# A change to a kernel

A Trainium2 kernel in raw Bass. Each change is traced through the code before it is run; then its result is given, and at the end why.

## The inputs

From the reference program:

~~~python
D_MODEL = 1024
BATCH = 1
SEQ = 128
DEPTH = 1
DEC_BATCH = 1
DEC_SEQ = 512
PAST_LEN = 128
GRID_W = 64
HEAD_DIM = 64
N_HEADS = 8
N_KV_HEADS = 2
ATTN_W = N_HEADS * HEAD_DIM
KV_W = N_KV_HEADS * HEAD_DIM
D_CONV = D_MODEL // 2
MIX_W = ATTN_W + D_CONV
IN_W = ATTN_W + 2 * KV_W + 2 * D_CONV
CONV_WIDTH = 31
CONV_PAD = CONV_WIDTH // 2
Q_BLOCK = 128
ROPE_THETA = 10000.0
ROPE_AXIS_DIM = HEAD_DIM // 2
N_EXPERTS = 16
CAPACITY_FACTOR = 2
D_FF_EXPERT = 1024
EPS = 1e-6
kernel_name = "hybrid_dit_gqa_conformer_ecmoe_step"
_drawn_inputs = setup_inputs
def setup_inputs(seed: int = 0) -> dict:
    key = jax.random.key(seed)
    ks = jax.random.split(key, 24)
    f32 = jnp.float32
    nrm = lambda k, s, sc: jax.random.normal(k, s, f32) * sc
    gain = lambda k, s: 1.0 + 0.05 * jax.random.normal(k, s, f32)
    return {
        "x_prompt": nrm(ks[0], (BATCH, SEQ, D_MODEL), 1.0),
        "x_sample": nrm(ks[1], (DEC_BATCH, DEC_SEQ, D_MODEL), 1.0),
        "c": nrm(ks[2], (DEC_BATCH, D_MODEL), 1.0),
        "c_ctx": nrm(ks[3], (D_MODEL,), 1.0),
        "cache_k": nrm(ks[4], (DEC_BATCH, DEPTH, PAST_LEN, N_KV_HEADS, HEAD_DIM), 1.0),
        "cache_v": nrm(ks[5], (DEC_BATCH, DEPTH, PAST_LEN, N_KV_HEADS, HEAD_DIM), 1.0),
        "w_mod": nrm(ks[6], (DEPTH, D_MODEL, 6 * D_MODEL), 0.5 * D_MODEL ** -0.5),
        "b_mod": nrm(ks[7], (DEPTH, 6 * D_MODEL), 0.01),
        "g_pre_mix": gain(ks[8], (DEPTH, D_MODEL)),
        "g_post_mix": gain(ks[9], (DEPTH, D_MODEL)),
        "g_pre_ffn": gain(ks[10], (DEPTH, D_MODEL)),
        "g_post_ffn": gain(ks[11], (DEPTH, D_MODEL)),
        "w_in": nrm(ks[12], (DEPTH, D_MODEL, IN_W), D_MODEL ** -0.5),
        "q_norm": gain(ks[13], (DEPTH, HEAD_DIM)),
        "k_norm": gain(ks[14], (DEPTH, HEAD_DIM)),
        "conv_w": nrm(ks[15], (DEPTH, CONV_WIDTH, D_CONV), CONV_WIDTH ** -0.5),
        "conv_b": nrm(ks[16], (DEPTH, D_CONV), 0.01),
        "conv_ln_g": gain(ks[17], (DEPTH, D_CONV)),
        "conv_ln_b": nrm(ks[18], (DEPTH, D_CONV), 0.01),
        "w_out": nrm(ks[19], (DEPTH, MIX_W, D_MODEL), MIX_W ** -0.5),
        "w_router": nrm(ks[20], (DEPTH, D_MODEL, N_EXPERTS), D_MODEL ** -0.5),
        "w_gate": nrm(ks[21], (DEPTH, N_EXPERTS, D_MODEL, D_FF_EXPERT), D_MODEL ** -0.5),
        "w_up": nrm(ks[22], (DEPTH, N_EXPERTS, D_MODEL, D_FF_EXPERT), D_MODEL ** -0.5),
        "w_down": nrm(ks[23], (DEPTH, N_EXPERTS, D_FF_EXPERT, D_MODEL), D_FF_EXPERT ** -0.5),
    }
def setup_inputs(seed=0):
    import zlib
    import numpy as np
    out = dict(_drawn_inputs(seed))
    spreads = {}
    factors = {'g_post_ffn': 3.901, 'q_norm': 8.0, 'conv_b': 2.798, 'conv_ln_b': 2.85}
    for name, (base, spread) in spreads.items():
        noise = np.random.default_rng([zlib.crc32(name.encode()), seed]).standard_normal(out[name].shape)
        drawn = base * np.exp(spread * noise) if base else spread * noise
        out[name] = __import__('jax').numpy.asarray(drawn.astype(out[name].dtype))
    for name, factor in factors.items():
        out[name] = (out[name] * factor).astype(out[name].dtype)
    return out
~~~

## The kernel

This version passes the check below. Parts that the changes do not touch are left out, as marked.

~~~python
import numpy as np
import concourse.bass as bass
import concourse.mybir as mybir
P = 128
D = 1024
KC = D // P
NLAT, NCTX = 512, 128
NTOK = NLAT + NCTX
LT = NLAT // P
NT = NTOK // P
HD, NH, NKV = 64, 8, 2
AW, KVW, DC = NH * HD, NKV * HD, 512
CC = DC // P
TAPS, PAD = 31, 15
NE, F = 16, 1024
CL, CP = 2 * NLAT // NE, 2 * NCTX // NE
CS = CL + CP
EPS = 1e-6
PRODS = 3
HALF = 512
MOD_CHUNKS = 6 * KC
RING = 8
# ... lines 23 to 28 stand in the diff
TILES = [4, 0, 1, 2, 3]
SCAT0 = 16 * NT
def tok(i):
    return slice(i * P, (i + 1) * P)
def ycols(i):
    return slice(CTX_Y, CTX_Y + P) if i == LT else slice(i * P, (i + 1) * P)
def build(nc, a, outs):
    F32, U32 = mybir.dt.float32, mybir.dt.uint32
    ALU, ACT, AX = mybir.AluOpType, mybir.ActivationFunctionType, mybir.AxisListType
    def sb(name, shape, dt=F32):
        return nc.alloc_sbuf_tensor(name, shape, dt)
    def sem(name):
        return nc.alloc_semaphore(name)
    ring = sb("ring", [P, RING, KC * HALF])
    scratch = ring[:, PRE:RING, :].rearrange("p s n -> p (s n)")
    xn = scratch[:, 0:NT * D].rearrange("p (t d) -> p t d", d=D)
    xjunk = scratch[:, NT * D:(NT + 1) * D]
# ... lines 46 to 48 left out
    prob = scratch[:, at:at + 2 * NTOK].rearrange("p (b n) -> p b n", n=NTOK); at += 2 * NTOK
    probT = scratch[:, at:at + 4 * NTOK].rearrange("p (b n) -> p b n", n=NTOK); at += 2 * NTOK
# ... lines 51 to 90 left out
    nmax = sb("nmax", [P, NT * NH])
    rsum = sb("rsum", [P, NT * NH])
    rinv = sb("rinv", [P, NT, NH])
    rt_max = sb("rt_max", [P, NT])
    rt_sum = sb("rt_sum", [P, NT])
    rt_inv = sb("rt_inv", [P, NT])
    rt_exp = sb("rt_exp", [P, 2, NE])
    aff = sb("aff", [P, 2, NE])
# ... lines 99 to 107 stand in the diff
    modrow_b = rows[:, :, 0:HALF]
    cos = rows[:, 0, 0:NT * HD].rearrange("p (t d) -> p t d", d=HD)
    sin = rows[:, 0, NT * HD:2 * NT * HD].rearrange("p (t d) -> p t d", d=HD)
    gain = rows[:, 1, 0:NTOK]
    kcache = rows[:, 0, 640:640 + KVW]
    prow = rows[:, 0, 768:768 + P]
    cw_rows = rows[:, 0, 896:896 + P]
    pick2 = rows[0:2, 1, 640:640 + 2 * P].rearrange("p (g n) -> p g n", n=P)
    wra = cond[:].rearrange("p k n -> p (k n)").rearrange("p (g k e) -> p g k e", g=2, e=NE)
# ... lines 117 to 133 stand in the diff
    PROWS = PCND + 2 * KC
    table = nc.dram_tensor("norm_rows", [NTOK, D], F32).ap()
    accum = nc.dram_tensor("expert_sum", [NTOK, D], F32).ap()
    y_prompt, y_sample, new_k, new_v = outs
    x_rows = [a["x_sample"][0, tok(i), :] for i in range(LT)] + [a["x_prompt"][0]]
    y_rows = [y_sample[0, tok(i), :] for i in range(LT)] + [y_prompt[0]]
    w_mod, w_in, w_out = a["w_mod"][0], a["w_in"][0], a["w_out"][0]
    def cols(w, c0, n):
        return w[:, c0:c0 + n].rearrange("(k p) n -> p k n", p=P)
    GT0 = AW + 2 * KVW + DC
    pre_units = ([cols(w_mod, n * HALF, HALF) for n in range(4)]
                 + [cols(w_in, GT0, DC), cols(w_in, AW + 2 * KVW, DC)]
                 + [cols(w_in, AW, 2 * KVW), cols(w_in, 0, AW)]
                 + [cols(w_mod, n * HALF, HALF) for n in range(4, 12)]
                 + [cols(w_out, n * HALF, HALF) for n in range(2)])
    U_GT, U_A, U_KV, U_Q, U_MOD, U_WO = 4, 5, 6, 7, 8, 16
# ... lines 150 to 156 stand in the diff
    x_in = [sem(f"x_in{i}") for i in range(NT)]
    params_in, cw_in, tab_in, wr_in, kc_in, vc_in = (
        sem(n) for n in ("params_in", "cw_in", "tab_in", "wr_in", "kc_in", "vc_in"))
    ident_in = sem("ident_in")
    consts = sem("consts")
    pT, pcols = sem("pT"), sem("pcols")
    cond_tanh, cond_ok = sem("cond_tanh"), sem("cond_ok")
    mod_mm, mod_ok, mod_raw = sem("mod_mm"), sem("mod_ok"), sem("mod_raw")
    ss_ok, rs_ok, xn_ok = sem("ss_ok"), sem("rs_ok"), sem("xn_ok")
    xT_mm, hT_act, hT_dve = sem("xT_mm"), sem("hT_act"), sem("hT_dve")
    glu_mm, gt_ok, glu_ok, pads = sem("glu_mm"), sem("gt_ok"), sem("glu_ok"), sem("pads")
    prod_ok, add_ok, modrow_ok, modrow_mm = sem("prod_ok"), sem("add_ok"), sem("modrow_ok"), sem("modrow_mm")
    rowsum_ok, rep_ok, rinvT_mm, rinvT_ok = sem("rowsum_ok"), sem("rep_ok"), sem("rinvT_mm"), sem("rinvT_ok")
    ln_ms, ln_rsT, wra_ok, shr_mm, shr_ok, rb_mm, rb_ok = (
        sem(n) for n in ("ln_ms", "ln_rsT", "wra_ok", "shr_mm", "shr_ok", "rb_mm", "rb_ok"))
    small_in = sem("small_in")
    conv_dve, conv_pool, pool_step = sem("conv_dve"), sem("conv_pool"), sem("pool_step")
    qkv_mm, qkv_cp, qk_sq, qk_ss, qk_rs, rope_ok = (
        sem(n) for n in ("qkv_mm", "qkv_cp", "qk_sq", "qk_ss", "qk_rs", "rope_ok"))
    gain_ok = sem("gain_ok")
    qkT_mm, qkT_cp = sem("qkT_mm"), sem("qkT_cp")
    g_mm, g_ok = sem("g_mm"), sem("g_ok")
    s_mm, max_ok, exp_ok, t_mm, pt_dve, pt_act, pv_mm = (
        sem(n) for n in ("s_mm", "max_ok", "exp_ok", "t_mm", "pt_dve", "pt_act", "pv_mm"))
    o_norm, ot_mm, ot_ok = sem("o_norm"), sem("ot_mm"), sem("ot_ok")
    ln_mm, ln_cen, ln_sq_ok, ln_rs_ok, ln_yn, ln_th, conv_ok = (
        sem(n) for n in ("ln_mm", "ln_cen", "ln_sq_ok", "ln_rs_ok", "ln_yn", "ln_th", "conv_ok"))
    out_mm, oss_ok, ors_ok, x1_ok, xss_ok, xrs_ok, xn2_ok = (
        sem(n) for n in ("out_mm", "oss_ok", "ors_ok", "x1_ok", "xss_ok", "xrs_ok", "xn2_ok"))
    table_in = [sem("table_in0"), sem("table_in1")]
    x2T_mm, h2_act, h2_dve, rt_mm, rt_mx, rt_ex, aff_ok, affT_mm, affT_ok = (
        sem(n) for n in ("x2T_mm", "h2_act", "h2_dve", "rt_mm", "rt_mx", "rt_ex", "aff_ok", "affT_mm", "affT_ok"))
    top_ok, topT_mm, slots_ok, picked = sem("top_ok"), sem("topT_mm"), sem("slots_ok"), sem("picked")
# ... lines 190 to 195 stand in the diff
    fin_in = [sem(f"fin_in{i}") for i in range(NT)]
    fss_ok, frs_ok, fin_ok, y_done, kv_done = (
        sem(n) for n in ("fss_ok", "frs_ok", "fin_ok", "y_done", "kv_done"))
    act_step, dve_step, zero_ok = sem("act_step"), sem("dve_step"), sem("zero_ok")
    def stepper(eng, s):
        count = [0]
        def step(ins):
            count[0] += 1
            ins.then_inc(s, 1)
            eng.wait_ge(s, count[0])
        return step
    heads = [(t, i, h) for t, i in enumerate(TILES) for h in range(NH)]
# ... lines 208 to 217 left out
    s_buf = {st: 2 * (k % 2) for k, st in enumerate(stages)}
# ... lines 219 to 222 left out
    def _(sp):
        sp.dma_start(prow[PCND:PCND + KC, :], a["c"][0].rearrange("(c p) -> c p", p=P)).then_inc(params_in, 16)
        sp.dma_start(prow[PCND + KC:PROWS, :], a["c_ctx"].rearrange("(c p) -> c p", p=P)).then_inc(params_in, 16)
        for r, name, n in ((PB_MOD, "b_mod", MOD_CHUNKS), (PG, "g_pre_mix", KC), (PG + KC, "g_post_mix", KC)):
            sp.dma_start(prow[r:r + n, :], a[name][0].rearrange("(c p) -> c p", p=P)).then_inc(params_in, 16)
        for n, src in enumerate(pre_units):
            if n == 2:
                for i in range(NT):
                    sp.dma_start(x[:, i, :], x_rows[i]).then_inc(x_in[i], 16)
# ... lines 232 to 248 stand in the diff
            sp.dma_start(fin[:, i, :], accum[tok(i), :]).then_inc(fin_in[i], 16)
        for i in range(NT):
            sp.wait_ge(fin_ok, i + 1)
            sp.dma_start(y_rows[i], fin[:, i, :]).then_inc(y_done, 16)
        sp.wait_ge(y_done, 16 * NT)
    @block.gpsimd
    def _(pool):
        step = stepper(pool, pool_step)
# ... lines 257 to 264 left out
        def root(n, src, dst, scale, ready, value, done):
            pool.wait_ge(ready, value)
            tmp = ms[:, n[0]:n[1]]
            step(nc.gpsimd.tensor_scalar(tmp, src, scale, EPS, ALU.mult, ALU.add))
            nc.gpsimd.tensor_tensor(dst, tmp, nhalf[:].to_broadcast([P, n[1] - n[0]]), ALU.pow).then_inc(done, 1)
# ... lines 270 to 277 left out
        def conv(n):
            for k in range(taps[0], min(TAPS, taps[0] + n)):
# ... lines 280 to 282 left out
                nc.gpsimd.tensor_tensor(y[:, CC - 1, :], y[:, CC - 1, :], taps_out[:, k % PRODS, :], ALU.add).then_inc(add_ok, 1)
# ... lines 284 to 293 left out
        pool.sem_inc(conv_pool, 1)
        for t in range(NT):
            if t == 3:
                pool.wait_ge(ln_ms, 1)
                nc.gpsimd.tensor_tensor(ln_rs[:], ln_m[:], nhalf[:].to_broadcast([P, NT]), ALU.pow).then_inc(ln_rs_ok, 1)
# ... lines 299 to 303 left out
            nc.gpsimd.tensor_copy(rinv_rep.rearrange("p (h d) -> p h d", d=HD),
                                  rinv[:, t, :].unsqueeze(2).to_broadcast([P, NH, HD])).then_inc(rep_ok, 1)
        for t in range(NT):
            for n, ready, done in ((NT + t, oss_ok, ors_ok), (2 * NT + t, xss_ok, xrs_ok)):
                pool.wait_ge(ready, 2 * (t + 1))
                step(nc.gpsimd.tensor_scalar(ms[:, n:n + 1], ss[:, n:n + 1], EPS, ss2[:, n:n + 1], ALU.add, ALU.add))
                nc.gpsimd.tensor_tensor(rs[:, n:n + 1], ms[:, n:n + 1], nhalf[:], ALU.pow).then_inc(done, 1)
        def gather(q, value, gvalue, first):
            pool.wait_ge(picked, value)
            if not first:
                pool.wait_ge(xgT_mm, gvalue)
            pool.sem_inc(pool_turn, 1)
            nc.gpsimd.indirect_dma_start(
                out=xg[0:CS, q % 2, :], out_offset=None, in_=table,
                in_offset=bass.IndirectOffsetOnAxis(ap=idx_of[q][:, :1], axis=0)).then_inc(gathered[q % 2], 16)
        pool.wait_ge(table_in[0], 16 * 3)
        pool.wait_ge(table_in[1], 16 * 2)
        gather(0, 1, 0, True)
        gather(1, 2, 0, True)
        def group(b, last):
            for q in range(GROUP):
                e = b * GROUP + q
# ... lines 326 to 332 stand in the diff
                    out=accum, out_offset=bass.IndirectOffsetOnAxis(ap=idx_of[q][:, :1], axis=0),
                    in_=ys[:, q % 2, :], in_offset=None, compute_op=ALU.add).then_inc(scattered, 16)
        with pool.Fori(0, NE // GROUP - 1) as b:
            group(b, False)
        group(NE // GROUP - 1, True)
        for i in range(NT):
            n = 3 * NT + i
            pool.wait_ge(fss_ok, i + 1)
            nc.gpsimd.tensor_scalar(ms[:, n:n + 1], ss[:, n:n + 1], 1.0 / D, EPS, ALU.mult, ALU.add).then_inc(pool_fin, 1)
# ... lines 342 to 344 left out
    def _(act):
        step = stepper(act, act_step)
# ... lines 347 to 357 left out
        for h in range(NH + NKV):
            src = a["q_norm" if h < NH else "k_norm"]
            act.dma_start(gain[:, h * HD:(h + 1) * HD], src[0:1, :].to_broadcast([P, HD])).then_inc(tab_in, 16)
        act.dma_start(wr[:], a["w_router"][0].rearrange("(k p) e -> p k e", p=P)).then_inc(wr_in, 16)
        act.wait_ge(pcols, 1)
        nc.scalar.activation(cond_t[:], pcol[:, PCND:PROWS], ACT.Tanh, scale=0.5).then_inc(cond_tanh, 1)
        for i in range(NT):
            act.wait_ge(x_in[i], 16)
            step(nc.scalar.activation(xjunk, x[:, i, :], ACT.Square, accum_out=ss[:, i:i + 1]))
            act.sem_inc(ss_ok, 1)
        def mod_rows(m, bank, dst):
# ... lines 369 to 371 left out
            nc.scalar.activation(dst[:, m % 2, :], ps[:, bank, :], ACT.Copy).then_inc(modrow_ok, 1)
# ... lines 373 to 376 left out
        for c in range(0, KC, 2):
            act.wait_ge(xT_mm, c + 1)
            nc.scalar.activation(big[:, c, 0:NLAT], ps[:, 4 + c % 4, :], ACT.Identity,
                                 scale=a1[:, c, 0:1], bias=mod[:, c, 0:1]).then_inc(hT_act, 1)
        act.wait_ge(xT_mm, KC + 1)
        for c in range(4):
            nc.scalar.activation(big[:, c, NLAT:NTOK], ps[:, 0, c * P:(c + 1) * P], ACT.Identity,
                                 scale=a1[:, c, 1:2], bias=mod[:, c, 1:2]).then_inc(hT_act, 1)
        for c in range(CC):
            act.wait_ge(glu_mm, c + 1)
            nc.scalar.activation(u[:, c, PAD:PAD + NLAT], ps[:, 4 + c, :], ACT.Tanh, scale=0.5).then_inc(gt_ok, 1)
            nc.scalar.activation(u[:, c, 2 * PAD + NLAT:CU - PAD], ps[:, c, 0:P], ACT.Tanh, scale=0.5).then_inc(gt_ok, 1)
# ... lines 389 to 392 left out
        def products(n):
            for k in range(taps[0], min(TAPS, taps[0] + n)):
# ... lines 395 to 397 left out
                else:
                    if k > PRODS:
                        act.wait_ge(add_ok, k - PRODS)
                    nc.scalar.activation(taps_out[:, k % PRODS, :], u[:, c3, k:k + CY], ACT.Copy,
                                         scale=cw[:, k, c3:c3 + 1]).then_inc(prod_ok, 1)
            taps[0] = min(TAPS, taps[0] + n)
        def copies(t):
# ... lines 405 to 411 left out
            nc.scalar.activation(qk[:, t % 2, 0:AW].rearrange("p (j g d) -> p g j d", g=2, d=HD),
                                 ps[:, 4 + t % 2, :].rearrange("p (g j d) -> p g j d", g=2, d=HD), ACT.Copy).then_inc(qkv_cp, 1)
            nc.scalar.activation(qk[:, t % 2, AW:NTOK], ps[:, 6 + t % 2, 0:KVW], ACT.Copy).then_inc(qkv_cp, 1)
            nc.scalar.activation(v[:, i if i < LT else NT, :], ps[:, 6 + t % 2, KVW:2 * KVW], ACT.Copy).then_inc(qkv_cp, 1)
# ... lines 416 to 419 left out
        def transposed(t):
            i = TILES[t]
            act.wait_ge(qkT_mm, 2 * (t + 1))
            nc.scalar.activation(qT[:, :, tok(i)], ps[:, t % 2, :].rearrange("p (j n) -> p j n", n=P), ACT.Copy).then_inc(qkT_cp, 1)
            at = NTOK if i == LT else i * P
            nc.scalar.activation(kT[:, at:at + P], ps[:, 2, 0:P], ACT.Copy).then_inc(qkT_cp, 1)
        for t in range(NT):
            products(4)
            copies(t)
            if t == 1:
                act.wait_ge(rope_ok, 1)
                act.dma_start(new_k[0, 0].rearrange("s h d -> s (h d)"), qk[:, 0, AW:NTOK]).then_inc(new_k_done, 16)
# ... lines 432 to 441 left out
        def g_out(base):
            for n in range(4):
                act.wait_ge(g_mm, base + n + 1)
                nc.scalar.activation(gtile[:, n // 2, (n % 2) * 512:(n % 2 + 1) * 512], ps[:, (4 if base == 0 else 2) + n, :],
                                     ACT.Copy).then_inc(g_ok, 1)
        act.wait_ge(modrow_mm, 8)
        g_out(0)
        def exp(n):
# ... lines 450 to 459 left out
            act.sem_inc(exp_ok, 1)
        def first_four(n):
# ... lines 462 to 467 left out
            nc.scalar.activation(probT[:, n % 4, 0:w], ps[:, 4, 0:w], ACT.Copy).then_inc(pt_act, 1)
        def sums_out(t):
# ... lines 470 to 472 left out
            nc.scalar.activation(rinvT, ps[:, 7, :], ACT.Copy).then_inc(rinvT_ok, 1)
        for n in range(NU + 4):
# ... lines 475 to 480 left out
            if n == LN_SQ_AT:
                act.wait_ge(ln_cen, 2)
                nc.scalar.activation(ln_sq[:, :, 0:NLAT], y[:, :, 0:NLAT], ACT.Square).then_inc(ln_sq_ok, 1)
                nc.scalar.activation(ln_sq[:, :, NLAT:NTOK], y[:, :, CTX_Y:CY], ACT.Square).then_inc(ln_sq_ok, 1)
            c = n - SILU_AT
            if 0 <= c < CC:
                act.wait_ge(ln_yn, 2)
                step(nc.scalar.activation(y[:, c, :], y[:, c, :], ACT.Identity, scale=lnc[:, 0, c:c + 1], bias=lnc[:, 1, c:c + 1]))
                nc.scalar.activation(ln_tanh[:, c, :], y[:, c, :], ACT.Tanh).then_inc(ln_th, 1)
# ... lines 490 to 495 left out
        def squares(t):
            for half in range(2):
                act.wait_ge(out_mm, 2 * t + half + 1)
# ... lines 499 to 504 left out
                step(nc.scalar.activation(rows[:, t % 2, half * HALF:(half + 1) * HALF], ps[:, 2 * (t % 2) + half, :],
                                          ACT.Square, scale=D ** -0.5, accum_out=dst))
                act.sem_inc(oss_ok, 1)
        def epilogue(t):
            i = TILES[t]
            n = 2 * NT + t
            for half in range(2):
                act.wait_ge(x1_ok, 2 * t + half + 1)
                dst = (ss, ss2)[half][:, n:n + 1]
                step(nc.scalar.activation(rows[:, t % 2, half * HALF:(half + 1) * HALF], x[:, i, half * HALF:(half + 1) * HALF],
                                          ACT.Square, scale=D ** -0.5, accum_out=dst))
                act.sem_inc(xss_ok, 1)
            act.wait_ge(x2T_mm, 2 * t + 1)
            nc.scalar.activation(big[:, 0:4, tok(i)], ps[:, 4, :].rearrange("p (c n) -> p c n", n=P), ACT.Copy).then_inc(h2_act, 1)
            act.wait_ge(xrs_ok, t + 1)
            nc.scalar.activation(rows[:, t % 2, :], x[:, i, :], ACT.Copy, scale=rs[:, n:n + 1]).then_inc(xn2_ok, 1)
            act.wait_ge(xn2_ok, t + 1)
            act.dma_start(table[tok(i), :], rows[:, t % 2, :]).then_inc(table_in[t % 2], 16)
            act.wait_ge(rt_mx, t + 1)
            step(nc.scalar.activation(rt_exp[:, t % 2, :], rlog[:, t % 2, :], ACT.Exp, bias=rt_max[:, t:t + 1],
                                      accum_out=rt_sum[:, t:t + 1]))
            act.sem_inc(rt_ex, 1)
        for t in range(NT):
# ... lines 528 to 546 stand in the diff
            if i >= 1:
                act.wait_ge(act_fin, i)
            nc.scalar.activation(rows[:, 0, :], fin[:, i, :], ACT.Square, accum_out=ss[:, n:n + 1]).then_inc(act_fin, 1)
            act.wait_ge(act_fin, i + 1)
            act.sem_inc(fss_ok, 1)
        act.wait_ge(kv_done, 16)
        act.wait_ge(new_k_done, 16)
    @block.tensor
    def _(pe):
        def used(ins, unit):
            ins.then_inc(units_used if unit >= NPRE - PRE else pre_used, 1)
        def wait_unit(n):
            pe.wait_ge(landed[n % PRE], 16 * (n // PRE + 1))
        def T(out, in_, k=P):
            return nc.tensor.transpose(out, in_, ident[0:k, 0:k])
        pe.wait_ge(ident_in, 16)
        pe.wait_ge(params_in, 16 * 10)
        T(ps[:, 0, 0:PROWS], prow[0:PROWS, :], PROWS).then_inc(pT, 1)
        pe.wait_ge(cw_in, 16)
        T(ps[:, 1, 0:TAPS * CC], cw_rows[0:TAPS * CC, :], TAPS * CC).then_inc(pT, 1)
        pe.wait_ge(kc_in, 16)
        T(ps[:, 3, 0:P], kcache[:]).then_inc(pT, 1)
        def modulate(n, bank):
            unit = n if n < 4 else U_MOD + n - 4
            wait_unit(unit)
# ... lines 572 to 577 left out
            pe.sem_inc(units_used if unit >= NPRE - PRE else pre_used, 1)
# ... lines 579 to 611 left out
        for m in range(2 * CC):
            unit = U_GT + m // CC
            wait_unit(unit)
# ... lines 615 to 622 left out
            if m % CC == CC - 1:
                pe.wait_ge(glu_mm, m + 1)
                pe.sem_inc(pre_used, 1)
# ... lines 626 to 666 left out
        def g_tiles(layer, bank, done):
            for n in range(4):
                g, half = n // 2, n % 2
# ... lines 670 to 733 left out
        def after(what):
# ... lines 735 to 788 left out
        def out_project(t):
# ... lines 790 to 794 left out
            for n in range(2):
                if t >= 2:
                    pe.wait_ge(x1_ok, 2 * (t - 2) + n + 1)
                unit = U_WO + n
                wait_unit(unit)
# ... lines 800 to 806 left out
                if t == NT - 1:
                    pe.wait_ge(out_mm, 2 * t + n + 1)
                    pe.sem_inc(units_used, 1 + n * (RING - PRE))
        def route(t):
            i = TILES[t]
            g = 1 if i == LT else 0
            for half in range(2):
                pe.wait_ge(x1_ok, 2 * t + half + 1)
                if t >= 1:
                    pe.wait_ge(h2_act if half == 0 else h2_dve, t)
# ... lines 817 to 826 left out
            for k in range(KC):
# ... lines 828 to 831 left out
                ins = nc.tensor.matmul(ps[:, 6, 0:NE], big[:, k, tok(i)], wra[:, g, k, :], start=(k == 0), stop=(k == KC - 1))
            ins.then_inc(rt_mm, 1)
        def transpose_aff(t):
# ... lines 835 to 839 left out
            T(ps[0:NE, 7, 0:P], aff[:, t % 2, :]).then_inc(affT_mm, 1)
# ... lines 841 to 843 left out
                route(t - 1)
                if t >= 2:
                    transpose_aff(t - 2)
        route(NT - 1)
        transpose_aff(NT - 2)
        transpose_aff(NT - 1)
        pe.wait_ge(h2_act, NT)
# ... lines 851 to 895 stand in the diff
    @block.vector
    def _(dve):
        V = nc.vector
        step = stepper(dve, dve_step)
        dve.wait_ge(pT, 1)
        V.tensor_copy(pcol[:, 0:PROWS], ps[:, 0, 0:PROWS]).then_inc(pcols, 1)
        dve.wait_ge(pT, 2)
        V.tensor_scalar(cw[:].rearrange("p t c -> p (t c)"), ps[:, 1, 0:TAPS * CC], 0.5, None, ALU.mult).then_inc(pcols, 1)
        dve.wait_ge(pT, 3)
        V.tensor_copy(kT[:, NLAT:NTOK], ps[:, 3, 0:P]).then_inc(pcols, 1)
        dve.wait_ge(pcols, 3)
        step(V.tensor_scalar(lnc[:, 0, :], pcol[:, PLG:PLG + CC], 0.5, None, ALU.mult))
        step(V.tensor_scalar(lnc[:, 1, :], pcol[:, PLB:PLB + CC], 0.5, None, ALU.mult))
        dve.sem_inc(pcols, 1)
        dve.wait_ge(cond_tanh, 1)
        step(V.scalar_tensor_tensor(cond_s[:], cond_t[:], 1.0, pcol[:, PCND:PROWS], ALU.add, ALU.mult))
        dve.wait_ge(consts, 2)
        V.tensor_scalar(cond[:, :, 0:2].rearrange("p k g -> p g k"), cond_s[:].rearrange("p (g k) -> p g k", g=2), 0.5, None,
                        ALU.mult).then_inc(cond_ok, 1)
        for i in range(NT):
            dve.wait_ge(rs_ok, i + 1)
            V.tensor_scalar(xn[:, i, :], x[:, i, :], rs[:, i:i + 1], None, ALU.mult).then_inc(xn_ok, 1)
# ... lines 918 to 922 left out
        dve.sem_inc(mod_ok, 1)
        dve.wait_ge(scattered, SCAT0)
        for c in range(1, KC, 2):
            dve.wait_ge(xT_mm, c + 1)
            V.tensor_scalar(big[:, c, 0:NLAT], ps[:, 4 + c % 4, :], a1[:, c, 0:1], mod[:, c, 0:1],
                            ALU.mult, ALU.add).then_inc(hT_dve, 1)
        dve.wait_ge(xT_mm, KC + 1)
        for c in range(4, KC):
            V.tensor_scalar(big[:, c, NLAT:NTOK], ps[:, 2, (c - 4) * P:(c - 3) * P], a1[:, c, 1:2], mod[:, c, 1:2],
                            ALU.mult, ALU.add).then_inc(hT_dve, 1)
        dve.wait_ge(tab_in, 16 * 12)
        step(V.tensor_scalar(gain[:, 0:AW], gain[:, 0:AW], HD ** -0.5, None, ALU.mult))
        for c in range(CC):
            dve.wait_ge(glu_mm, CC + c + 1)
            dve.wait_ge(gt_ok, 2 * (c + 1))
            for lo, hi, bank in ((PAD, PAD + NLAT, 4 + c), (2 * PAD + NLAT, CU - PAD, c)):
                V.scalar_tensor_tensor(u[:, c, lo:hi], u[:, c, lo:hi], 1.0, ps[:, bank, 0:hi - lo],
                                       ALU.add, ALU.mult).then_inc(glu_ok, 1)
# ... lines 941 to 944 left out
        def conv(n):
            for k in range(taps[0], min(TAPS, taps[0] + n)):
                for c in range(CC - 1):
                    if k == 0:
                        V.tensor_scalar(y[:, c, :], u[:, c, 0:CY], cw[:, 0, c:c + 1], pcol[:, PCB + c:PCB + c + 1],
                                        ALU.mult, ALU.add).then_inc(conv_dve_step, 1)
                    else:
                        dve.wait_ge(conv_dve_step, (CC - 1) * (k - 1) + c + 1)
                        V.scalar_tensor_tensor(y[:, c, :], u[:, c, k:k + CY], cw[:, k, c:c + 1], y[:, c, :],
                                               ALU.mult, ALU.add).then_inc(conv_dve_step, 1)
# ... lines 955 to 957 left out
        for t in range(NT):
            i = TILES[t]
            dve.wait_ge(qk_sq, t + 1)
            V.tensor_reduce(hss[:, t % 2, :], qk2.rearrange("p (h d) -> p h d", d=HD), AX.X, ALU.add).then_inc(qk_ss, 1)
# ... lines 962 to 970 left out
            for s in range(2):
                tab = sn[:, s].unsqueeze(1).to_broadcast([P, NHH, 2, 16])
                V.tensor_tensor(part[:, s], pair[:, 1 - s], tab, ALU.mult).then_inc(rope_half, 1)
# ... lines 974 to 976 left out
            V.tensor_tensor(cur, cur, rope_a, ALU.add).then_inc(rope_ok, 1)
# ... lines 978 to 980 left out
        dve.sem_inc(mod_ok, 1)
        dve.wait_ge(shr_mm, 1)
        V.tensor_copy(sh_rows[:], ps[0:2, 3, 64:64 + NE]).then_inc(shr_ok, 1)
        dve.wait_ge(rb_mm, 1)
        V.tensor_copy(rbias[:].rearrange("p g e -> p (g e)"), ps[:, 3, 128:128 + 2 * NE]).then_inc(rb_ok, 1)
# ... lines 986 to 1006 left out
        def between(what):
            s = s_buf[what]
            if what.startswith("mod"):
                m = int(what[3:])
                dve.wait_ge(modrow_mm, m + 1)
                V.tensor_tensor(mod[:, 4 * m:4 * m + 4, :], ps[:, s + 1, 0:8].rearrange("p (c n) -> p c n", n=2),
                                both(pcol[:, 4 * m:4 * m + 4]), ALU.add).then_inc(mod_raw, 1)
            elif what == "mean":
                dve.wait_ge(ln_mm, 1)
                V.tensor_tensor(y[:, :, 0:NLAT], y[:, :, 0:NLAT],
                                ps[:, s, :].unsqueeze(1).to_broadcast([P, CC, NLAT]), ALU.subtract).then_inc(ln_cen, 1)
                V.tensor_tensor(y[:, :, CTX_Y:CY], y[:, :, CTX_Y:CY],
                                ps[:, s + 1, 0:P].unsqueeze(1).to_broadcast([P, CC, NCTX]), ALU.subtract).then_inc(ln_cen, 1)
            elif what == "var":
                dve.wait_ge(ln_mm, 2)
                V.tensor_scalar(ln_m[:], ps[:, s, 0:NT], EPS, None, ALU.add).then_inc(ln_ms, 1)
            else:
                dve.wait_ge(ln_mm, 3)
                V.tensor_tensor(y[:, :, 0:NLAT], y[:, :, 0:NLAT],
                                ps[:, s, :].unsqueeze(1).to_broadcast([P, CC, NLAT]), ALU.mult).then_inc(ln_yn, 1)
                V.tensor_tensor(y[:, :, CTX_Y:CY], y[:, :, CTX_Y:CY],
                                ps[:, s + 1, 0:P].unsqueeze(1).to_broadcast([P, CC, NCTX]), ALU.mult).then_inc(ln_yn, 1)
        head_max(0)
        for n in range(NU + 3):
# ... lines 1031 to 1034 left out
            if n + 1 == CONV_AT[-1] + 1:
                conv(TAPS)
                dve.wait_ge(conv_dve_step, (CC - 1) * TAPS)
                dve.sem_inc(conv_dve, 1)
# ... lines 1039 to 1042 left out
            if n + 1 == GATE_AT:
                dve.wait_ge(ln_th, CC)
                V.scalar_tensor_tensor(y[:], ln_tanh, 1.0, y[:], ALU.add, ALU.mult).then_inc(conv_ok, 1)
# ... lines 1046 to 1051 left out
            if n == 17:
# ... lines 1053 to 1057 left out
                dve.sem_inc(wra_ok, 1)
        def epilogue(t):
# ... lines 1060 to 1064 left out
            for half in range(2):
                cs = slice(half * HALF, (half + 1) * HALF)
                step(V.scalar_tensor_tensor(rows[:, t % 2, cs], ps[:, 2 * (t % 2) + half, :], rs[:, NT + t:NT + t + 1],
                                            gtile[:, g, cs], ALU.mult, ALU.mult))
                V.tensor_tensor(x[:, i, cs], x[:, i, cs], rows[:, t % 2, cs], ALU.add).then_inc(x1_ok, 1)
        def h2(t):
# ... lines 1071 to 1085 left out
            V.tensor_scalar(aff[:, t % 2, :], rt_exp[:, t % 2, :], rt_inv[:, t:t + 1], None, ALU.mult).then_inc(aff_ok, 1)
        def aff_out(t):
            dve.wait_ge(affT_mm, t + 1)
            V.tensor_copy(affT[:, tok(TILES[t])], ps[0:NE, 7, 0:P]).then_inc(affT_ok, 1)
        def top(cols_, at, rounds, tiles):
            dve.wait_ge(affT_ok, tiles)
            w = affT[:, cols_]
            for r in range(rounds):
                o = slice(at + 8 * r, at + 8 * r + 8)
                step(V.max(topv[:, o], w))
                step(V.max_index(topi[:, o], topv[:, o], w))
                if r < rounds - 1:
                    step(V.match_replace(w, topv[:, o], w, -1.0))
        for t in range(NT):
            epilogue(t)
            h2(t)
            if t >= 1:
                aff_out(t - 1)
            if t == 2:
# ... lines 1105 to 1110 stand in the diff
        top(slice(0, NLAT), 0, CL // 8, NT)
# ... lines 1112 to 1156 stand in the diff
        for i in range(NT):
            n = 3 * NT + i
            dve.wait_ge(frs_ok, i + 1)
            V.scalar_tensor_tensor(fin[:, i, :], fin[:, i, :], rs[:, n:n + 1], gtile[:, 1 if i == LT else 0, :],
                                   ALU.mult, ALU.mult).then_inc(fin_mul, 1)
            dve.wait_ge(fin_mul, i + 1)
            V.tensor_tensor(fin[:, i, :], fin[:, i, :], x[:, i, :], ALU.add).then_inc(fin_ok, 1)
    block.__exit__(None, None, None)
_INS = ['x_prompt', 'x_sample', 'c', 'c_ctx', 'cache_k', 'cache_v', 'w_mod', 'b_mod', 'g_pre_mix', 'g_post_mix',
        'g_pre_ffn', 'g_post_ffn', 'w_in', 'q_norm', 'k_norm', 'conv_w', 'conv_b', 'conv_ln_g', 'conv_ln_b',
        'w_out', 'w_router', 'w_gate', 'w_up', 'w_down']
_OUTS = [(1, NCTX, D), (1, NLAT, D), (1, 1, NCTX, NKV, HD), (1, 1, NCTX, NKV, HD)]
def _constants():
    grid, half = 64, HD // 4
    freqs = (np.float32(10000.0) ** (-np.arange(half, dtype=np.float32) / np.float32(half))).astype(np.float32)
    pos = np.arange(NLAT)
    cos, sin = np.ones((NTOK, HD), np.float32), np.zeros((NTOK, HD), np.float32)
    for axis, p in enumerate((pos // grid, pos % grid)):
        ang = p.astype(np.float32)[:, None] * freqs[None, :]
        at = axis * 2 * half
        cos[:NLAT, at:at + half] = cos[:NLAT, at + half:at + 2 * half] = np.cos(ang)
# ... lines 1178 to 1190 left out
    for name, value in [(n, np.ascontiguousarray(inputs[n])) for n in _INS] + list(_constants().items()):
# ... lines 1192 to 1197 left out
~~~

## The check

Each version is built for the chip and then run in the instruction-level simulator with its race detector on. The run must end, and the outputs must be finite and agree with the reference within bounds. A version can fail by a data race, a semaphore race, a deadlock, NaN or inf, wrong values, a read of memory that it has not written, or a refusal by the build. The simulator fills memory that was never written with NaN and refuses most reads of bytes that still belong to an earlier tile.

## Change 1, to the kernel above

~~~diff
--- before.py
+++ after.py
@@ -23,6 +23,10 @@
 PRE = 6
 GROUP = 4
 UNITS = 6
+QR = 32
+GS = -(-CS // QR)
+CSP = GS * QR
+QN = D // (GS + 1)
 CU = PAD + NLAT + PAD + NCTX + PAD
 CY = NLAT + PAD + NCTX
 CTX_Y = NLAT + PAD
@@ -99,9 +103,9 @@
     topv = sb("topv", [NE, CS])
     topi = sb("topi", [NE, CS], U32)
     topf = sb("topf", [NE, CS])
-    gateT = sb("gateT", [CS, NE])
+    gate3 = sb("gate3", [P, GS, NE])
     idxT = sb("idxT", [CS, NE], U32)
-    gate_of = sb("gate_of", [CS, GROUP, 1])
+    gate_of = sb("gate_of", [P, GROUP, GS])
     idx_of = [sb(f"idx_of{i}", [CS, 1], U32) for i in range(GROUP)]
     affT = kT[0:NE, 0:NTOK]
     modrow_a = gtile[:, 0, :].rearrange("p (b n) -> p b n", n=HALF)
@@ -117,17 +121,22 @@
     qT = big[:, 0:4, :]
     attnT = big[:, 4:8, :]
     flat = big[:].rearrange("p c n -> p (c n)")
-    xT = [flat[:, i * 640:(i + 1) * 640].rearrange("p (c n) -> p c n", n=CS) for i in range(2)]
-    hid = [flat[:, (2 + i) * 640:(3 + i) * 640].rearrange("p (c n) -> p c n", n=CS) for i in range(2)]
-    tanh_g = flat[:, 4 * 640:5 * 640].rearrange("p (b n) -> p b n", b=2)
-    act_g = flat[:, 5 * 640:6 * 640].rearrange("p (b n) -> p b n", b=2)
-    a2x = flat[:, 6 * 640:7 * 640].rearrange("p (c n) -> p c n", n=CS)
-    sh2x = flat[:, 7 * 640:8 * 640].rearrange("p (c n) -> p c n", n=CS)
+    BUF = KC * CSP
+    xT = [flat[:, i * BUF:(i + 1) * BUF].rearrange("p (c n) -> p c n", n=CSP) for i in range(2)]
+    hid = flat[:, 2 * BUF:3 * BUF].rearrange("p (c n) -> p c n", n=CSP)
+    tanh_g = flat[:, 3 * BUF:3 * BUF + GS * QN]
+    act_g = flat[:, 4 * BUF:4 * BUF + GS * QN]
+    a2x = flat[:, 5 * BUF:5 * BUF + KC * CS].rearrange("p (c n) -> p c n", n=CS)
+    gq = flat[0:NE, 5 * BUF + KC * CS:5 * BUF + KC * CS + GS * P].rearrange("p (r n) -> p r n", n=P)
+    assert 5 * BUF + KC * CS + GS * P <= KC * NTOK
+    sh2x = v[:].rearrange("p t n -> p (t n)")[:, 0:KC * CS].rearrange("p (c n) -> p c n", n=CS)
     xg = rows
     yflat = y[:].rearrange("p c n -> p (c n)")
     ys = yflat[0:CS, 0:2 * D].rearrange("p (b n) -> p b n", n=D)
     fin = ring[:, 0:2, :].rearrange("p s n -> p (s n)")[:, 0:NT * D].rearrange("p (t d) -> p t d", d=D)
     ps = nc.alloc_psum_tensor("ps", [P, 8, 512], F32)
+    def two(bank):
+        return ps[:, bank:bank + 2, :].rearrange("p b n -> p (b n)")[:, 0:GS * QN]
     PB_MOD, PG = 0, MOD_CHUNKS
     PCB = PG + 4 * KC
     PLG, PLB, PCND = PCB + CC, PCB + 2 * CC, PCB + 3 * CC
@@ -150,7 +159,7 @@
     NPRE = len(pre_units)
     assert NPRE % PRE == 0
     def slot(s, n=HALF):
-        return ring[:, s, 0:KC * n].rearrange("p (k n) -> p k n", n=n)
+        return ring[:, s, 0:KC * (n if n < HALF else HALF)].rearrange("p (k n) -> p k n", n=n)
     landed = [sem(f"landed{s}") for s in range(RING)]
     pre_used = sem("pre_used")
     units_used = sem("units_used")
@@ -190,6 +199,7 @@
     gathered = [sem("gathered0"), sem("gathered1")]
     xgT_mm, xTe_ok, th_ok, hid_ok, ye_act, ye_dve = (
         sem(n) for n in ("xgT_mm", "xTe_ok", "th_ok", "hid_ok", "ye_act", "ye_dve"))
+    hidT_mm, hidc_act, hidc_dve, gate_at = (sem(n) for n in ("hidT_mm", "hidc_act", "hidc_dve", "gate_at"))
     mul_ok, silu_ok, conv_dve_step, rope_half, fin_mul, pool_fin, act_fin, new_k_done, pool_turn = (
         sem(n) for n in ("mul_ok", "silu_ok", "conv_dve_step", "rope_half", "fin_mul", "pool_fin", "act_fin", "new_k_done", "pool_turn"))
     scattered = sem("scattered")
@@ -232,17 +242,26 @@
             if n >= PRE:
                 sp.wait_ge(pre_used, n - PRE + 1)
             sp.dma_start(slot(n % PRE, src.shape[2]), src).then_inc(landed[n % PRE], 16)
-        def group(b):
+        def unit(j, w, e, half):
+            src = a[w][0, e].rearrange("(h k p) n -> h p k n", p=P, h=2)[half]
+            sp.dma_start(slot(j % RING, D), src).then_inc(landed[j % RING], 16)
+        for half in range(2):
+            sp.wait_ge(units_used, half + 1)
+            unit(half, "w_gate", 0, half)
+        def group(b, last):
             for q in range(GROUP):
                 e = b * GROUP + q
-                for n, (w, half) in enumerate((("w_gate", 0), ("w_up", 0), ("w_gate", 1), ("w_up", 1),
-                                               ("w_down", 0), ("w_down", 1))):
-                    j = UNITS * q + n
-                    sp.wait_ge(units_used, b * (GROUP * UNITS) + (j + 1))
-                    src = a[w][0, e].rearrange("(k p) n -> p k n", p=P)[:, :, half * HALF:(half + 1) * HALF]
-                    sp.dma_start(slot(j % RING), src).then_inc(landed[j % RING], 16)
-        with sp.Fori(0, NE // GROUP) as b:
-            group(b)
+                n = 2 + UNITS * q
+                for w, after in (("w_up", 0), ("w_gate", 1), ("w_down", 0)):
+                    if after and last and q == GROUP - 1:
+                        continue
+                    for half in range(2):
+                        sp.wait_ge(units_used, b * (GROUP * UNITS) + (n + 1))
+                        unit(n, w, e + after, half)
+                        n += 1
+        with sp.Fori(0, NE // GROUP - 1) as b:
+            group(b, False)
+        group(NE // GROUP - 1, True)
         sp.wait_ge(scattered, SCAT0 + 16 * NE)
         sp.wait_ge(units_used, RING + UNITS * NE)
         for i in range(NT):
@@ -326,7 +345,7 @@
                 if not (last and q >= 2):
                     gather((q + 2) % GROUP, e + 3, e + 1, False)
                 pool.wait_ge(ye_act, e + 2)
-                pool.wait_ge(ye_dve, e + 2)
+                pool.wait_ge(ye_dve, e * GS + 2 * GS)
                 pool.wait_ge(scattered, e * 16 + SCAT0)
                 pool.sem_inc(pool_turn, 1)
                 nc.gpsimd.indirect_dma_start(
@@ -528,19 +547,29 @@
             squares(t)
             epilogue(t)
         g_out(4)
-        def group(b):
+        nc_tanh = lambda: nc.scalar.activation(tanh_g, two(0), ACT.Tanh, scale=0.5).then_inc(th_ok, 1)
+        act.sem_inc(ye_act, 1)
+        act.wait_ge(units_used, RING + 2)
+        nc_tanh()
+        def group(b, last):
             for q in range(GROUP):
                 e = b * GROUP + q
-                for j in range(2):
-                    act.wait_ge(units_used, e * UNITS + (RING + 2 * j + 2))
-                    act.wait_ge(hid_ok, e * 2 + (j + 1))
-                    nc.scalar.activation(tanh_g[:, j, :], ps[:, 2 + 2 * j, 0:4 * CS], ACT.Tanh, scale=0.5).then_inc(th_ok, 1)
-                act.wait_ge(units_used, e * UNITS + (RING + 5))
+                end = last and q == GROUP - 1
+                act.wait_ge(hidT_mm, e + 1)
+                hp = ps[:, 6, :].rearrange("p (b n) -> p b n", n=P)
+                nc.scalar.activation(hid[:, 0:4, :], hp[:, :, 0:CSP], ACT.Copy).then_inc(hidc_act, 1)
+                nc.scalar.activation(hid[:, 6:8, 0:2 * QR].rearrange("p h (r t) -> p r h t", r=2),
+                                     hp[:, :, CSP:P].rearrange("p (r h) t -> p r h t", r=2), ACT.Copy).then_inc(hidc_act, 1)
+                if not end:
+                    act.wait_ge(units_used, e * UNITS + (RING + 6))
+                    act.wait_ge(silu_ok, e + 1)
+                    nc_tanh()
+                act.wait_ge(units_used, e * UNITS + (RING + (6 if end else 8)))
                 act.wait_ge(scattered, e * 16 + (SCAT0 - 16))
-                nc.scalar.activation(ys[:, q % 2, 0:512], ps[0:CS, 6, :], ACT.Copy, scale=gate_of[:, q, :]).then_inc(ye_act, 1)
-        act.sem_inc(ye_act, 1)
-        with act.Fori(0, NE // GROUP) as b:
-            group(b)
+                nc.scalar.activation(ys[:, q % 2, 0:GS * QN], two(4)[0:CS, :], ACT.Copy).then_inc(ye_act, 1)
+        with act.Fori(0, NE // GROUP - 1) as b:
+            group(b, False)
+        group(NE // GROUP - 1, True)
         for i in range(NT):
             act.wait_ge(fin_in[i], 16)
             n = 3 * NT + i
@@ -851,45 +880,62 @@
         pe.wait_ge(h2_dve, NT)
         g_tiles(1, 2, g_mm)
         pe.wait_ge(top_ok, 1)
-        T(ps[0:CS, 6, 0:NE], topv[:], NE).then_inc(topT_mm, 1)
         T(ps[0:CS, 7, 0:NE], topf[:], NE).then_inc(topT_mm, 1)
+        pe.wait_ge(top_ok, 2)
+        for r in range(GS):
+            ins = T(ps[:, 6, r * NE:(r + 1) * NE], gq[:, r, :], NE)
+        ins.then_inc(topT_mm, 1)
+        def product(x_, w, half, bank):
+            out = two(bank)
+            for k in range(4):
+                c = 4 * half + k
+                for qd, g, lo, n in ((3, 0, 0, QN), (0, 0, 0, 2 * QN), (1, 1, 0, 2 * QN), (3, 1, QN, QN), (2, 2, 0, 2 * QN),
+                                     (0, 0, 2 * QN, QN), (3, 2, 2 * QN, QN), (1, 1, 2 * QN, QN), (2, 2, 2 * QN, QN)):
+                    src = w[:, k, GS * QN:D] if qd == GS else w[:, k, lo:lo + n]
+                    ins = nc.tensor.matmul(out[qd * QR:(qd + 1) * QR, lo:lo + n], x_[:, c, g * QR:(g + 1) * QR], src,
+                                           start=(c == 0 and lo % HALF == 0), stop=(c == KC - 1 and not (qd == GS and lo == 0)))
+            ins.then_inc(units_used, 1)
         def transpose_x(q, value):
             pe.wait_ge(gathered[q % 2], value)
             for c in range(KC):
-                ins = T(ps[:, c // 4, (c % 4) * CS:(c % 4 + 1) * CS], xg[0:CS, q % 2, c * P:(c + 1) * P], CS)
+                ins = T(ps[:, 6 + c // 4, (c % 4) * CS:(c % 4 + 1) * CS], xg[0:CS, q % 2, c * P:(c + 1) * P], CS)
             ins.then_inc(xgT_mm, 1)
         pe.wait_ge(g_ok, 8)
         pe.wait_ge(slots_ok, 1)
         transpose_x(0, 16)
+        pe.wait_ge(xTe_ok, 2)
+        for half in range(2):
+            pe.wait_ge(landed[half], 16 * (NPRE // PRE + 1))
+            product(xT[0], slot(half, D), half, 0)
         def group(b, last):
             for q in range(GROUP):
                 e = b * GROUP + q
                 def unit(n):
-                    j = UNITS * q + n
+                    j = 2 + UNITS * q + n
                     uses = NPRE // PRE if j % RING < PRE else 0
                     pe.wait_ge(landed[j % RING], b * (16 * GROUP * UNITS // RING) + 16 * (uses + j // RING + 1))
-                    return slot(j % RING)
-                pe.wait_ge(xTe_ok, e * 2 + 2)
+                    return slot(j % RING, D)
+                end = last and q == GROUP - 1
+                product(xT[q % 2], unit(0), 0, 2)
+                if not end:
+                    transpose_x((q + 1) % GROUP, b * (16 * GROUP // 2) + 16 * ((q + 1) // 2 + 1))
+                product(xT[q % 2], unit(1), 1, 2)
+                if not end:
+                    pe.wait_ge(xTe_ok, e * 2 + 4)
+                    pe.wait_ge(silu_ok, e + 1)
+                    product(xT[(q + 1) % 2], unit(2), 0, 0)
+                pe.wait_ge(hid_ok, e * GS + GS)
+                for m in range(2 * GS):
+                    ins = T(ps[:, 6 + m // 4, (m % 4) * P:(m % 4 + 1) * P], act_g[:, m * P:(m + 1) * P])
+                ins.then_inc(hidT_mm, 1)
+                if not end:
+                    product(xT[(q + 1) % 2], unit(3), 1, 0)
+                pe.wait_ge(hidc_act, e * 2 + 2)
+                pe.wait_ge(hidc_dve, e * 2 + 2)
+                pe.wait_ge(ye_act, e + 1)
+                pe.wait_ge(ye_dve, e * GS + GS)
                 for half in range(2):
-                    pe.wait_ge(hid_ok, e * 2 + (half + 1))
-                    for m in range(2):
-                        w = unit(2 * half + m)
-                        for f in range(4):
-                            for k in range(KC):
-                                ins = nc.tensor.matmul(ps[:, 2 + 2 * half + m, f * CS:(f + 1) * CS], w[:, k, f * P:(f + 1) * P],
-                                                       xT[q % 2][:, k, :], start=(k == 0), stop=(k == KC - 1))
-                        ins.then_inc(units_used, 1)
-                if not (last and q == GROUP - 1):
-                    transpose_x((q + 1) % GROUP, b * (16 * GROUP // 2) + 16 * ((q + 1) // 2 + 1))
-                for n in range(2):
-                    w = unit(4 + n)
-                    pe.wait_ge(ye_act if n == 0 else ye_dve, e + 1)
-                    for f in range(KC):
-                        if n == 0 and f % 4 == 0:
-                            pe.wait_ge(hid_ok, e * 2 + (3 + f // 4))
-                        ins = nc.tensor.matmul(ps[0:CS, 6 + n, :], hid[q % 2][:, f, :], w[:, f, :],
-                                               start=(f == 0), stop=(f == KC - 1))
-                    ins.then_inc(units_used, 1)
+                    product(hid, unit((2 if end else 4) + half), half, 4)
         with pe.Fori(0, NE // GROUP - 1) as b:
             group(b, False)
         group(NE // GROUP - 1, True)
@@ -1105,6 +1151,9 @@
                 top(slice(NLAT, NTOK), CL, CP // 8, 1)
         aff_out(NT - 1)
         dve.wait_ge(rt_mm, NT)
+        for buf in xT:
+            V.memset(buf[:, :, CS:CSP], 0.0)
+        V.memset(gq, 0.0)
         for dst, src in ((a2x, a2[:]), (sh2x, mod[:, 24:32, :])):
             step(V.tensor_copy(dst[:, :, 0:CL], src[:, :, 0:1].to_broadcast([P, KC, CL])))
             step(V.tensor_copy(dst[:, :, CL:CS], src[:, :, 1:2].to_broadcast([P, KC, CP])))
@@ -1112,45 +1161,68 @@
         step(V.tensor_copy(topf[:, 0:CL], topi[:, 0:CL]))
         step(V.tensor_scalar(topf[:, CL:CS], topi[:, CL:CS], float(NLAT), None, ALU.add))
         dve.sem_inc(top_ok, 1)
-        dve.wait_ge(topT_mm, 2)
-        step(V.tensor_copy(gateT[:], ps[0:CS, 6, 0:NE]))
+        step(V.tensor_copy(gq[:, :, 0:CS], topv[:].unsqueeze(1).to_broadcast([NE, GS, CS])))
+        for r in range(GS):
+            n = min(QR, CS - r * QR)
+            step(V.tensor_copy(gq[:, r, GS * QR:GS * QR + n], topv[:, r * QR:r * QR + n]))
+        dve.sem_inc(top_ok, 1)
+        dve.wait_ge(topT_mm, 1)
         step(V.tensor_copy(idxT[:], ps[0:CS, 7, 0:NE]))
-        def pick(e, q):
-            V.tensor_copy(gate_of[:, q, :], gateT[:, bass.ds(e, 1)])
+        def pick_tokens(e, q):
             V.tensor_copy(idx_of[q][:], idxT[:, bass.ds(e, 1)]).then_inc(picked, 1)
+        def pick_gates(e, q):
+            V.tensor_copy(gate_of[:, q, :].unsqueeze(2), gate3[:, :, bass.ds(e, 1)]).then_inc(gate_at, 1)
         def columns(q, value):
             dve.wait_ge(xgT_mm, value)
             for j in range(2):
-                src = ps[:, j, 0:4 * CS].rearrange("p (c n) -> p c n", n=CS)
-                V.tensor_tensor(xT[q % 2][:, 4 * j:4 * j + 4, :], src, a2x[:, 4 * j:4 * j + 4, :], ALU.mult).then_inc(mul_ok, 1)
+                src = ps[:, 6 + j, 0:4 * CS].rearrange("p (c n) -> p c n", n=CS)
+                V.tensor_tensor(xT[q % 2][:, 4 * j:4 * j + 4, 0:CS], src, a2x[:, 4 * j:4 * j + 4, :], ALU.mult).then_inc(mul_ok, 1)
             for j in range(2):
                 dve.wait_ge(mul_ok, value * 2 + (j - 1))
-                V.tensor_tensor(xT[q % 2][:, 4 * j:4 * j + 4, :], xT[q % 2][:, 4 * j:4 * j + 4, :],
+                V.tensor_tensor(xT[q % 2][:, 4 * j:4 * j + 4, 0:CS], xT[q % 2][:, 4 * j:4 * j + 4, 0:CS],
                                 sh2x[:, 4 * j:4 * j + 4, :], ALU.add).then_inc(xTe_ok, 1)
+        pick_tokens(0, 0)
+        pick_tokens(1, 1)
+        dve.wait_ge(topT_mm, 2)
+        step(V.tensor_scalar(gate3[:].rearrange("p r e -> p (r e)"), ps[:, 6, 0:GS * NE], 0.5, None, ALU.mult))
         dve.sem_inc(slots_ok, 1)
-        pick(0, 0)
-        pick(1, 1)
-        dve.sem_inc(hid_ok, 2)
-        dve.sem_inc(ye_dve, 1)
+        pick_gates(0, 0)
+        pick_gates(1, 1)
+        dve.sem_inc(ye_dve, GS)
         columns(0, 1)
+        def silu(value):
+            dve.wait_ge(th_ok, value)
+            V.scalar_tensor_tensor(act_g, tanh_g, 1.0, two(0), ALU.add, ALU.mult).then_inc(silu_ok, 1)
+        silu(1)
         def group(b, last):
             for q in range(GROUP):
                 e = b * GROUP + q
+                end = last and q == GROUP - 1
                 if not (last and q >= 2):
                     dve.wait_ge(scattered, e * 16 + (SCAT0 - 16))
-                    pick(e + 2, (q + 2) % GROUP)
-                for j in range(2):
-                    dve.wait_ge(th_ok, e * 2 + (j + 1))
-                    V.scalar_tensor_tensor(act_g[:, j, :], tanh_g[:, j, :], 1.0, ps[:, 2 + 2 * j, 0:4 * CS],
-                                           ALU.add, ALU.mult).then_inc(silu_ok, 1)
-                    dve.wait_ge(silu_ok, e * 2 + (j + 1))
-                    V.scalar_tensor_tensor(hid[q % 2][:, 4 * j:4 * j + 4, :].rearrange("p c n -> p (c n)"), act_g[:, j, :], 0.5,
-                                           ps[:, 3 + 2 * j, 0:4 * CS], ALU.mult, ALU.mult).then_inc(hid_ok, 1)
-                if not (last and q == GROUP - 1):
+                    pick_tokens(e + 2, (q + 2) % GROUP)
+                    pick_gates(e + 2, (q + 2) % GROUP)
+                if not end:
                     columns((q + 1) % GROUP, e + 2)
-                dve.wait_ge(units_used, e * UNITS + (RING + 6))
+                dve.wait_ge(units_used, e * UNITS + (RING + 4))
+                dve.wait_ge(silu_ok, e + 1)
+                dve.wait_ge(gate_at, e + 1)
+                for r in range(GS):
+                    cs = slice(r * QN, (r + 1) * QN)
+                    V.scalar_tensor_tensor(act_g[:, cs], act_g[:, cs], gate_of[:, q, r:r + 1], two(2)[:, cs],
+                                           ALU.mult, ALU.mult).then_inc(hid_ok, 1)
+                dve.wait_ge(hidT_mm, e + 1)
+                hp = ps[:, 7, 0:2 * P].rearrange("p (b n) -> p b n", n=P)
+                V.tensor_copy(hid[:, 4:6, :], hp[:, :, 0:CSP]).then_inc(hidc_dve, 1)
+                V.tensor_copy(hid[:, 6:8, 2 * QR:CSP], hp[:, :, CSP:P]).then_inc(hidc_dve, 1)
+                if not end:
+                    silu(e + 2)
+                dve.wait_ge(units_used, e * UNITS + (RING + (6 if end else 8)))
                 dve.wait_ge(scattered, e * 16 + (SCAT0 - 16))
-                V.tensor_scalar(ys[:, q % 2, 512:1024], ps[0:CS, 7, :], gate_of[:, q, :], None, ALU.mult).then_inc(ye_dve, 1)
+                for r in range(GS):
+                    n = min(QR, CS - r * QR)
+                    V.tensor_copy(ys[r * QR:r * QR + n, q % 2, GS * QN:D],
+                                  two(4)[GS * QR:GS * QR + n, r * QN:(r + 1) * QN]).then_inc(ye_dve, 1)
         with dve.Fori(0, NE // GROUP - 1) as b:
             group(b, False)
         group(NE // GROUP - 1, True)
~~~

### Trace

1. The hunks.
- Constants: CS=80, QR=32, GS=3, CSP=96, QN=256.
- `gateT` becomes `gate3` [P,3,16]; `gate_of` becomes [P,4,3].
- `flat` is recut with BUF=768: xT 0..1536, hid 1536..2304, tanh_g 2304..3072, act_g 3072..3840, a2x 3840..4480, gq 4480..4864 (limit 5120). `sh2x` moves into `v`. `two(bank)` is 768 columns across two banks.
- `slot` views a unit as [4,1024].
- New semaphores hidT_mm, hidc_act, hidc_dve, gate_at.
- SP: order becomes gate0, then up(e), gate(e+1), down(e).
- Pool: the ye_dve wait is scaled by GS.
- ACT: one tanh on banks 0-1, hid copies from bank 6, ys from banks 4-5.
- PE: `product` on column tiles; transposes into banks 6-7.
- DVE: memsets, gq, gates folded into act_g, hid copies from bank 7, ys tail from bank 4-5 quadrant 3.

2. Ring counts. units_used is 8 before the experts (six pre units, the last adding 1+2). gate0 brings it to 10. Per expert: up 11,12, next gate 13,14, down 15,16 for e=0, matching `RING + 4`, `RING + 6`, `RING + 8`. For e=15 the base is 100: up 102, down 104 = `e * UNITS + RING + 6` = 104 = `RING + UNITS * NE`. SP unit J waits for J+1, which is the count after unit J-8, the last user of that slot. `landed`: j=2, b=0 waits 16·(3+0+1)=64; j=24 (slot 0) waits 16·(3+3+1)=112, from 3 pre loads plus J=0,8,16,24. The skipped gate at the end leaves n=22,23 for down, and PE takes `unit(2 + half)` with j=22,23. The counts agree.

3. Does `product` accumulate correctly? Bank A holds columns 0..512 and bank B 512..768. Per quadrant, start is set for lo=0 and lo=512 at c=0. Quadrant 3 in bank A starts with (3,0,0); (3,1,256) has no start and finds its bits clear, so it overwrites, the idiom that the Trainium skill's page "PSUM — Partial Sum Buffer" gives for disjoint columns. Each output lies in one bank, on partitions 32·qd. Quadrant 3 block g holds columns 768..1024 for token group g. In the last k the final entry (2,2,512) carries the increment, and matmuls complete in program order. The `stop` flags leave two stops in bank A quadrant 3 reduced to one, at (3,1).

4. Layout of hid. Transposes m=0..5 of act_g give f-chunk m for columns 0..96. Columns 96..128 give token group m//2, f-chunk 6+m%2. ACT copies m=0..3 as (r h) into hid[6:8, 0:64]; DVE copies m=4,5 into hid[4:6] and hid[6:8, 64:96]. gq row r holds topv at 0..80 and group r at 96.., so `gate3[p, r]` fits both regions; the 0.5 completes silu. Pad tokens 80..96 have xT=0 and gate=0. ys tail: r=2 has n=16, copied from partitions 96..112 to 64..80. The values map through, and every byte is written before it is read.

5. Are the memsets ordered? `V.memset(buf[:, :, CS:CSP], 0.0)` and `V.memset(gq, 0.0)` carry no increment. They follow `dve.wait_ge(rt_mm, NT)`, which covers route's reads of `big` and, through it, the h2 writes. The next DVE instructions are `step`s on other bytes: each increments at its own completion and DVE waits on it. The old `pick` used the same pattern, an unsignalled gate_of copy covered by the following `picked` increment. PSUM page: VectorE queues are strict FIFO, so the later stepped instruction stands behind the memsets; PE reads gq after top_ok 2, and reads xT after xTe_ok. This rests on a later increment covering an earlier DVE write, a small residual risk.

6. Banks 6-7 at setup. PE writes bank 7 (topT_mm 1), then bank 6 after top_ok 2. DVE's `step` copy from bank 7 and `step` read of bank 6 both precede slots_ok, which gates `transpose_x(0, 16)`. The gate0 product on banks 0-1 follows xTe_ok 2 and g_ok 8; up(0) on banks 2-3 follows g_ok 8.

7. Banks 6-7 in the loop. The hidT transposes of e overwrite what `columns` read for e+1: PE waited `xTe_ok, e * 2 + 4`, whose adds waited on mul_ok. At the end step, xTe_ok 32 was awaited in e=14. `transpose_x` in e+1 overwrites what the hid copies read: PE waited hidc_act and hidc_dve at 2e+2 before down(e). ACT reads bank 6 only, DVE bank 7 only at that point. DVE's `columns` read of bank 6 follows xgT_mm, which follows hidc_act.

8. Banks 0-3. gate(e+1) waits silu_ok e+1, and silu(e+1) waited th_ok e+1. ACT's next tanh waits units_used and silu_ok e+1, which also frees tanh_g. up(e+1) follows PE's wait on hid_ok 3e+3. act_g is rewritten by `silu(e + 2)` after DVE's `hidT_mm, e + 1` wait, so the transposes and the multiplies are both done. hid is rewritten after hidT_mm e+1, which PE issues after down(e-1). All of these are ordered.

9. Banks 4-5: do ACT and DVE collide? ACT reads `two(4)[0:CS, :]`, quadrants 0-2 of banks 4 and 5. DVE reads `two(4)[GS * QR:...]`, quadrant 3 of the same banks. Both start at units_used 16 for e=0 with no semaphore between them. The Trainium skill's PSUM page states that collisions are per bank and quadrant, and that different quadrants of one bank ran clean. The bytes are disjoint and both are reads. PE rewrites the banks after ye_act e+1 and ye_dve 3e+3 (initial 1 and 3). The writes to ys are disjoint in columns.

10. Gates and indices. `pick_gates(e + 2)` writes gate_of slot (q+2)%4, last read by the multiplies of e-2; DVE has since waited hidT_mm e-1, downstream of hid_ok. The wait `gate_at, e + 1`: increments are 1,2, then e+3 in trip e, all from one FIFO engine, so e+1 names expert e's pick. idx_of is guarded by `scattered`, as before. Pool waits ye_dve 3e+6, the value after expert e. ys slot reuse waits on scatter e-2.

11. Deadlock? `transpose_x` for e+1 now comes early. It needs gather e+1, issued in Pool trip e-1 after picked e+2 and xgT_mm e. The pick happens in DVE trip e-1 after scatter e-3. Scatter e-2 needs down(e-2), the copies into ys after it, scatter e-3, and gather e ahead of it in Pool's trip e-2. No cycle forms. At e=0, silu(1) needs th_ok 1, from units_used 10, which needs columns(0,1) before it.

12. Remaining places. `v`'s shape is left out; `v[:, NT, :]` with width 128 implies at least 768 columns, above 640. Its last readers are the attention matmuls, which PE finished before rt_mm 5. SBUF grows by about 150 bytes. Register use of the extra wait expressions in the loops and the builder's treatment of an output at partition 96 are not shown.

13. Weighing. No printed line gives a certain fault. The riskiest new access is the concurrent read of banks 4-5 by ACT and DVE, closed by the slices `[0:CS, :]` and `[GS * QR:GS * QR + n]` lying in different quadrants. Next come the unsignalled memsets and a build refusal of the column tiles or registers. The forecast is a pass.

Verdict before the run: it passes the check (chance of passing: 62 in 100).

### Result

The version passed the check.

## Why change 1 passed

A near version failed with a data race:

~~~text
PsumBankConflict: PSUM bank conflict (core 0): Activation READ(ps) and the earlier DVE READ(ps) both use PSUM bank 6, partitions 0-31, and nothing orders them: the earlier instruction is DVE instruction #372 and engine Activation is only synchronized with DVE instructions through #370.
Prior Instruction I-5903 : DVE TensorCopy out=[dt.float32@big_set+2112:[[5120, 128], [32, 2], [96, 2], [1, 32]]] in=[dt.float32@ps_set+3168:[[4096, 128], [128, 4], [1, 32]]]  update:S[hidc_dve]++1
[cut]
~~~

From that version to this one:

~~~diff
--- before.py
+++ after.py
@@ -557,6 +557,8 @@
                 end = last and q == GROUP - 1
                 act.wait_ge(hidT_mm, e + 1)
-                nc.scalar.activation(hid[:, 0:4, :], two(6).rearrange("p (b n) -> p b n", n=P)[:, 0:4, 0:CSP],
-                                     ACT.Copy).then_inc(hidc_act, 1)
+                hp = ps[:, 6, :].rearrange("p (b n) -> p b n", n=P)
+                nc.scalar.activation(hid[:, 0:4, :], hp[:, :, 0:CSP], ACT.Copy).then_inc(hidc_act, 1)
+                nc.scalar.activation(hid[:, 6:8, 0:2 * QR].rearrange("p h (r t) -> p r h t", r=2),
+                                     hp[:, :, CSP:P].rearrange("p (r h) t -> p r h t", r=2), ACT.Copy).then_inc(hidc_act, 1)
                 if not end:
                     act.wait_ge(units_used, e * UNITS + (RING + 6))
@@ -929,6 +931,6 @@
                 if not end:
                     product(xT[(q + 1) % 2], unit(3), 1, 0)
-                pe.wait_ge(hidc_act, e + 1)
-                pe.wait_ge(hidc_dve, e * GS + GS)
+                pe.wait_ge(hidc_act, e * 2 + 2)
+                pe.wait_ge(hidc_dve, e * 2 + 2)
                 pe.wait_ge(ye_act, e + 1)
                 pe.wait_ge(ye_dve, e * GS + GS)
@@ -1211,9 +1213,7 @@
                                            ALU.mult, ALU.mult).then_inc(hid_ok, 1)
                 dve.wait_ge(hidT_mm, e + 1)
-                hp = two(6).rearrange("p (b n) -> p b n", n=P)
-                V.tensor_copy(hid[:, 4:6, :], hp[:, 4:6, 0:CSP]).then_inc(hidc_dve, 1)
-                V.tensor_copy(hid[:, 6:8, 0:2 * QR].rearrange("p h (r t) -> p r h t", r=2),
-                              hp[:, 0:4, CSP:P].rearrange("p (r h) t -> p r h t", r=2)).then_inc(hidc_dve, 1)
-                V.tensor_copy(hid[:, 6:8, 2 * QR:CSP], hp[:, 4:6, CSP:P]).then_inc(hidc_dve, 1)
+                hp = ps[:, 7, 0:2 * P].rearrange("p (b n) -> p b n", n=P)
+                V.tensor_copy(hid[:, 4:6, :], hp[:, :, 0:CSP]).then_inc(hidc_dve, 1)
+                V.tensor_copy(hid[:, 6:8, 2 * QR:CSP], hp[:, :, CSP:P]).then_inc(hidc_dve, 1)
                 if not end:
                     silu(e + 2)
~~~

The easiest place to break was the evacuation of the six `hidT_mm` transposes, which land in `ps[:, 6 + m // 4, ...]`: m=0..3 in bank 6, m=4,5 in bank 7. ACT and DVE are released by the same wait, `hidT_mm, e + 1`, and no semaphore orders their copies. Two lines keep them apart: ACT's `hp = ps[:, 6, :]` and DVE's `hp = ps[:, 7, 0:2 * P]`.

In the near version DVE also copied `hp[:, 0:4, CSP:P]` of `two(6)`, the last 32 columns of each block in bank 6, while ACT read columns `0:CSP` of the same blocks. The message names that copy: I-5903 starts at 3168 = 6·512 + 96, takes four blocks at step 128, and increments `hidc_dve`. The ACT side is likely the `hid[:, 0:4, :]` copy. The columns were disjoint and both accesses were reads.

The deciding rule comes from the Trainium skill's page "PSUM — Partial Sum Buffer": two engines in one bank and quadrant collide, read against read included, whatever the columns. The message agrees. Moving that copy to ACT gives two increments per engine, hence PE's `e * 2 + 2` on both semaphores. On a chip: not run.

The trace in hindsight. Step 7 decided it: "ACT reads bank 6 only, DVE bank 7 only at that point"; the rule itself is stated in step 9.

Step 3 is right at "reduced to one, at (3,1)": of the two writers in bank A, quadrant 3, (3,0,0) has lo=0 and sets no `stop`, and (3,1,256) sets it at c=7 alone.

Step 5 rested partly on the old `pick`; step 12 inferred the shape of `v` from its printed use `v[:, i if i < LT else NT, :]`, since its declaration is left out. The result settles, for build and simulator only, the unsignalled memsets, the output at partition 96, register use, and the quadrant split of banks 4-5.

To carry over. When a change splits the evacuation of a PSUM result between ACT and DVE behind one shared wait, list the bank and quadrant of each copy's source; disjoint columns of one bank and quadrant do not separate two readers. Then recount the producer's waits against the copies each engine now issues.
